# A change to a kernel

A Trainium2 kernel in Tile for eight cores. Each change is traced through the code before it is run; then its result is given, and at the end why.

## The inputs

From the reference program:

~~~python
D_MODEL = 2048
BATCH = 1
SEQ = 512
DEPTH = 2
GRID_W = 64
Q_BLOCK = 128
NORM_EPS = 1e-6
ROPE_THETA = 10000.0
NEG_INF = -1e30
A_HEADS = 8
A_DQK = 64
A_DV = 2 * A_DQK
A_WIDTH = A_HEADS * A_DV
B_HEADS = 8
B_NOPE = 128
B_ROPE = 64
B_DV = 128
B_Q_RANK = 768
B_KV_RANK = 512
B_WIDTH = B_HEADS * B_DV
C_HEADS = 8
C_DH = 128
C_WIDTH = C_HEADS * C_DH
NA_KH = 8
NA_KW = 16
D_HEADS = 8
D_KV_HEADS = 2
D_DH = 128
D_WIDTH = D_HEADS * D_DH
EVEN_SPLITS = (A_HEADS * 2 * A_DQK, A_HEADS * 2 * A_DQK, A_WIDTH, A_WIDTH,
               B_Q_RANK, B_KV_RANK, B_ROPE, B_WIDTH)
ODD_SPLITS = (C_WIDTH, C_WIDTH, C_WIDTH, C_WIDTH,
              D_HEADS * D_DH, D_KV_HEADS * D_DH, D_KV_HEADS * D_DH, D_WIDTH)
EVEN_IN = sum(EVEN_SPLITS)
ODD_IN = sum(ODD_SPLITS)
N_EVEN = (DEPTH + 1) // 2
N_ODD = DEPTH // 2
kernel_name = "hybrid_diffattn_mla_natten_axialgqa_encoder"
_drawn_inputs = setup_float32
def setup_float32(seed: int = 0) -> dict:
    key = jax.random.key(0)
    ks = jax.random.split(key, 20)
    def nrm(k, shape, scale):
        return jax.random.normal(k, shape, jnp.float32) * scale
    def gain(k, shape):
        return 1.0 + 0.02 * jax.random.normal(k, shape, jnp.float32)
    return {
        "x": nrm(ks[0], (BATCH, SEQ, D_MODEL), 1.0),
        "pre_norm": gain(ks[1], (DEPTH, D_MODEL)),
        "post_norm": gain(ks[2], (DEPTH, D_MODEL)),
        "even_w_in": nrm(ks[3], (N_EVEN, D_MODEL, EVEN_IN), D_MODEL ** -0.5),
        "even_w_out": nrm(ks[4], (N_EVEN, A_WIDTH + B_WIDTH, D_MODEL), (A_WIDTH + B_WIDTH) ** -0.5),
        "diff_lambda_q1": nrm(ks[5], (N_EVEN, A_DQK), 0.1),
        "diff_lambda_k1": nrm(ks[6], (N_EVEN, A_DQK), 0.1),
        "diff_lambda_q2": nrm(ks[7], (N_EVEN, A_DQK), 0.1),
        "diff_lambda_k2": nrm(ks[8], (N_EVEN, A_DQK), 0.1),
        "diff_subln": gain(ks[9], (N_EVEN, A_DV)),
        "mla_q_norm": gain(ks[10], (N_EVEN, B_Q_RANK)),
        "mla_w_uq": nrm(ks[11], (N_EVEN, B_Q_RANK, B_HEADS * (B_NOPE + B_ROPE)), B_Q_RANK ** -0.5),
        "mla_kv_norm": gain(ks[12], (N_EVEN, B_KV_RANK)),
        "mla_w_ukv": nrm(ks[13], (N_EVEN, B_KV_RANK, B_HEADS * (B_NOPE + B_DV)), B_KV_RANK ** -0.5),
        "odd_w_in": nrm(ks[14], (N_ODD, D_MODEL, ODD_IN), D_MODEL ** -0.5),
        "odd_w_out": nrm(ks[15], (N_ODD, C_WIDTH + D_WIDTH, D_MODEL), (C_WIDTH + D_WIDTH) ** -0.5),
        "na_rpb": nrm(ks[16], (N_ODD, C_HEADS, 2 * NA_KH - 1, 2 * NA_KW - 1), 0.1),
        "gqa_q_norm": gain(ks[17], (N_ODD, D_DH)),
        "gqa_k_norm": gain(ks[18], (N_ODD, D_DH)),
    }
def setup_float32(seed=0):
    import zlib
    import numpy as np
    out = dict(_drawn_inputs(seed))
    spreads = {}
    factors = {'diff_lambda_q1': 64.0,
     'mla_q_norm': 8.0,
     'mla_kv_norm': 8.0,
     'gqa_q_norm': 8.0,
     'gqa_k_norm': 8.0,
     'diff_lambda_k2': 3.291,
     'diff_subln': 5.172,
     'na_rpb': 6.976}
    for name, (base, spread) in spreads.items():
        noise = np.random.default_rng([zlib.crc32(name.encode()), seed]).standard_normal(out[name].shape)
        drawn = base * np.exp(spread * noise) if base else spread * noise
        out[name] = __import__('jax').numpy.asarray(drawn.astype(out[name].dtype))
    for name, factor in factors.items():
        out[name] = (out[name] * factor).astype(out[name].dtype)
    return out
def setup_inputs():
    return {k: jnp.asarray(v).astype(jnp.bfloat16) for k, v in setup_float32(0).items()}
~~~

## The kernel

This version passes the check below.

~~~python
import math
import numpy as np
from concourse import mybir, bass
F32 = mybir.dt.float32
F16 = mybir.dt.float16
BF = mybir.dt.bfloat16
ACTF = mybir.ActivationFunctionType
OP = mybir.AluOpType
AX = mybir.AxisListType
GROUPS = [list(range(8))]
NBANK = {"a": 4, "s": 2, "w": 1, "o": 1}
def input_shard_spec():
    c = ("core_a", "core_b", "hbm")
    return {
        "mla_w_uq": (None, None, c),
        "mla_w_ukv": (None, None, c),
        "na_rpb": (None, c, None, None),
    }
def _consts():
    p = np.arange(128)
    ident = np.eye(128, dtype=np.float32)
    selh = (p[:, None] % 64 == p[None, :] % 64).astype(np.float32)
    sel8 = np.zeros((128, 8), np.float32)
    for r in range(64):
        sel8[r, r % 8] = 1.0
    kc = np.arange(64)[None, :]
    cc = (p % 64)[:, None]
    c0 = np.clip(cc - 8, 0, 48)
    mask = np.where((kc >= c0) & (kc < c0 + 16), 3e38, -1e30).astype(np.float32)
    flip = np.zeros((128, 64), np.float32)
    flip[np.arange(64), 63 - np.arange(64)] = 1.0
    f32 = np.concatenate([ident, selh, sel8, mask, flip], 1)
    t = np.arange(512, dtype=np.float64)
    inv = 10000.0 ** (-np.arange(32, dtype=np.float64) / 32)
    ang = t[None, :] * inv[:, None]
    cos, sin = np.cos(ang), np.sin(ang)
    tq = np.concatenate([cos, cos, -sin, sin], 0) * 192.0 ** -0.5
    cosd = np.concatenate([cos] * 4, 0)
    sind = np.concatenate([sin] * 4, 0)
    al = -np.abs(p[:, None] + 384 - np.arange(896)[None, :]).astype(np.float64)
    dupi = np.zeros((128, 128))
    dupr = np.zeros((128, 128))
    for m in range(128):
        i = m % 64
        dupi[i, m] = 1.0
        if i < 32:
            dupr[i + 32, m] = -1.0
        else:
            dupr[i - 32, m] = 1.0
    row, col = t // 64, t % 64
    ar, ac = row[:, None] * inv[None, :], col[:, None] * inv[None, :]
    dcos = np.concatenate([np.cos(ar), np.cos(ar), np.cos(ac), np.cos(ac)], 1)
    dsin = np.concatenate([-np.sin(ar), np.sin(ar), -np.sin(ac), np.sin(ac)], 1)
    dcos = dcos.reshape(4, 128, 128).transpose(1, 0, 2).reshape(128, 512)
    dsin = dsin.reshape(4, 128, 128).transpose(1, 0, 2).reshape(128, 512)
    f16 = np.concatenate([al, dupi, dupr, tq, cosd, sind, dcos, dsin], 1).astype(np.float16)
    return np.ascontiguousarray(f32), np.ascontiguousarray(f16)
def kernel(tc, ins, outs):
    nc = tc.nc
    V, S, P, T = nc.vector, nc.scalar, nc.gpsimd, nc.tensor
    ds = bass.ds
    pid = nc.partition_id()
    cf32, cf16 = _consts()
    cf32_d = nc.inline_tensor(cf32, name="cf32")
    cf16_d = nc.inline_tensor(cf16, name="cf16")
    slopes_d = nc.inline_tensor(
        np.repeat((2.0 ** (-np.arange(1, 9))).astype(np.float32)[:, None], 128, 1), name="slopes"
    )
    dq = cf16[:, 1152 + 1536:].reshape(128, 2, 4, 128)
    dq_d = nc.inline_tensor(np.ascontiguousarray(dq.transpose(2, 0, 1, 3)), name="dquart")
    NOSYNC = mybir.DependencyInfo(mybir.DependencyClass.NoSync, mybir.DependencyReason.DATA)
    SYNC = mybir.DependencyInfo(mybir.DependencyClass.Sync, mybir.DependencyReason.DATA)
    x = ins["x"]
    W0, W1 = ins["even_w_in"], ins["odd_w_in"]
    out = outs[0]
    EPS = 1e-6
    from contextlib import ExitStack
    es = ExitStack()
    with es:
        cp = es.enter_context(tc.sbuf_pool(name="cp", bufs=1))
        wp = es.enter_context(tc.sbuf_pool(name="wp", bufs=1))
        tp = es.enter_context(tc.sbuf_pool(name="tp", bufs=2))
        ps = es.enter_context(tc.psum_pool(name="ps", bufs=8))
        def bank(dt=F32, tag="w"):
            return ps.tile([128, 512 if dt == F32 else 1024], dt, name="bank" + tag, tag=tag, bufs=NBANK[tag])
        def after(ins_, other):
            tc.add_manual_dep(ins_.ins, other.ins.name, SYNC, reason="load pacing")
        xo = cp.tile([128, 1024], BF, name="xo", tag="xo")
        gpre1 = cp.tile([128, 1024], BF, name="gpre1", tag="gpre1")
        c32 = cp.tile([128, 392], F32, name="c32")
        for h in range(2):
            nc.sync.dma_start(out=xo[h * 64:(h + 1) * 64, :], in_=x[0, ds(pid * 64, 64), h * 1024:(h + 1) * 1024])
        S.dma_start(out=c32[:], in_=cf32_d[:, :])
        for h in range(2):
            S.dma_start(out=gpre1[h * 64:(h + 1) * 64, :],
                        in_=ins["pre_norm"][0:1, h * 1024:(h + 1) * 1024].broadcast_to([64, 1024]))
        def wcol(W, off, n):
            return W[0, :, ds(off, n)].rearrange("(k p) c -> p k c", p=128)
        wcv = wp.tile([128, 16, 168], BF, name="wcv")
        wva = wp.tile([128, 16, 128], BF, name="wva")
        wqk = wp.tile([128, 16, 256], BF, name="wqk", tag="wqk")
        wg = wp.tile([128, 16, 256], BF, name="wg", tag="wg")
        nc.sync.dma_start(out=wcv[:, :, 0:96], in_=wcol(W0, pid * 96 + 4096, 96))
        nc.sync.dma_start(out=wcv[:, :, 96:160], in_=wcol(W0, pid * 64 + 4864, 64))
        nc.sync.dma_start(out=wcv[:, :, 160:168], in_=wcol(W0, pid * 8 + 5376, 8))
        paced = []
        def load(t_, src):
            paced.append(nc.sync.dma_start(out=t_, in_=src))
            return paced[-1]
        smalls = []
        def small_load(t_, src):
            smalls.append(nc.sync.dma_start(out=t_, in_=src))
        ld_k = load(wqk[:, :, 128:256], wcol(W0, pid * 128 + 1024, 128))
        gcv = cp.tile([128, 160], BF, name="gcv")
        nc.sync.dma_start(out=gcv[:, 0:96], in_=ins["mla_q_norm"][0:1, ds(pid * 96, 96)].broadcast_to([128, 96]))
        nc.sync.dma_start(out=gcv[:, 96:160], in_=ins["mla_kv_norm"][0:1, ds(pid * 64, 64)].broadcast_to([128, 64]))
        slope = cp.tile([128, 1], F32, name="slope")
        nc.sync.dma_start(out=slope[:], in_=slopes_d[ds(pid, 1), :].rearrange("o p -> p o"))
        lam4 = cp.tile([128, 4, 64], BF, name="lam4")
        for i, nme in enumerate(("diff_lambda_q1", "diff_lambda_k1", "diff_lambda_q2", "diff_lambda_k2")):
            nc.sync.dma_start(out=lam4[:, i, :], in_=ins[nme][0:1, :].broadcast_to([128, 64]))
        subln = cp.tile([128, 128], BF, name="subln")
        nc.sync.dma_start(out=subln[:], in_=ins["diff_subln"][0:1, :].broadcast_to([128, 128]))
        c16 = cp.tile([128, cf16.shape[1]], F16, name="c16")
        nc.sync.dma_start(out=c16[:, 0:896], in_=cf16_d[:, 0:896])
        ld_q = load(wqk[:, :, 0:128], wcol(W0, pid * 128, 128))
        load(wva[:], wcol(W0, pid * 128 + 2048, 128))
        load(wg[:, :, 0:128], wcol(W0, pid * 128 + 3072, 128))
        ld_c = load(c16[:, 896:2688], cf16_d[:, 896:2688])
        ld_gb = load(wg[:, :, 128:256], wcol(W0, pid * 128 + 5440, 128))
        wukv = wp.tile([128, 4, 256], BF, name="wukv")
        load(wukv[:], ins["mla_w_ukv"][0, :, :].rearrange("(p k) c -> p k c", k=4))
        wuq = wp.tile([128, 6, 256], BF, name="wuq")
        uqv = ins["mla_w_uq"][0, :, :].rearrange("(p k) c -> p k c", k=6)
        load(wuq[:, :, 0:192], uqv)
        small_load(wuq[:, :, 192:224], uqv[:, :, 160:192])
        small_load(wuq[:, :, 224:256], uqv[:, :, 128:160])
        def wout(name, W, tag):
            w_ = wp.tile([128, 16, 256], BF, name=name, tag=tag)
            v_ = W[0, :, ds(pid * 256, 256)].rearrange("(k p) c -> p k c", p=128)
            for h in range(2):
                load(w_[:, h * 8:(h + 1) * 8, :], v_[:, h * 8:(h + 1) * 8, :])
            return w_
        wo1 = wout("wo1", ins["even_w_out"], "wo1")
        xr = cp.tile([128, 4, 256], BF, name="xr")
        small_load(xr[:], x[0, :, ds(pid * 256, 256)].rearrange("(t p) c -> p t c", p=128))
        gpost1 = cp.tile([128, 256], BF, name="gpost1")
        small_load(gpost1[:], ins["post_norm"][0:1, ds(pid * 256, 256)].broadcast_to([128, 256]))
        gpost2 = cp.tile([128, 256], BF, name="gpost2")
        small_load(gpost2[:], ins["post_norm"][1:2, ds(pid * 256, 256)].broadcast_to([128, 256]))
        g2row = cp.tile([2, 128], BF, name="g2row")
        small_load(g2row[:], ins["pre_norm"][1, ds(pid * 256, 256)].rearrange("(k p) -> k p", p=128))
        grp, qtr = pid // 4, pid % 4
        gkn = cp.tile([128, 2, 128], BF, name="gkn")
        small_load(gkn[:, 0, :], ins["gqa_q_norm"][0:1, :].broadcast_to([128, 128]))
        small_load(gkn[:, 1, :], ins["gqa_k_norm"][0:1, :].broadcast_to([128, 128]))
        dqt = cp.tile([128, 2, 128], F16, name="dqt")
        small_load(c16[:, 2688:3712], cf16_d[:, 2688:3712])
        small_load(dqt[:], dq_d[ds(qtr, 1), :, :, :].rearrange("o p a b -> p (o a) b"))
        w2v = wp.tile([128, 16, 256], BF, name="w2v")
        w2k = wp.tile([128, 16, 256], BF, name="w2k")
        w2c = wp.tile([128, 16, 256], BF, name="w2c")
        w2g = wp.tile([128, 16, 256], BF, name="w2g", tag="wg")
        load(w2v[:, :, 0:128], wcol(W1, pid * 128 + 2048, 128))
        load(w2v[:, :, 128:256], wcol(W1, pid * 128 + 4096, 128))
        load(w2k[:, :, 0:128], wcol(W1, grp * 128 + 5120, 128))
        load(w2k[:, :, 128:256], wcol(W1, grp * 128 + 5376, 128))
        load(w2c[:, :, 0:128], wcol(W1, pid * 128 + 1024, 128))
        load(w2c[:, :, 128:256], wcol(W1, pid * 128, 128))
        n_early = len(paced)
        load(w2g[:, :, 0:128], wcol(W1, pid * 128 + 3072, 128))
        load(w2g[:, :, 128:256], wcol(W1, pid * 128 + 5632, 128))
        wo2 = wout("wo2", ins["odd_w_out"], "wqk")
        for n, d in enumerate(paced):
            if n >= 4:
                after(d, paced[n - 2])
        warm = cp.tile([1, 2], F32, name="warm")
        V.memset(warm[:], 0.0)
        S.activation(warm[:], warm[:], ACTF.Exp)
        identf = c32[:, 0:128]
        selh = c32[:, 128:256]
        maskc = c32[:, 264:328]
        o_ = [0]
        def seg(n):
            a = o_[0]
            o_[0] += n
            return c16[:, a:a + n]
        alb, dupi, dupr, tq, cosd, sind, dcos, dsin = [seg(n) for n in (896, 128, 128, 512, 512, 512, 512, 512)]
        identh = cp.tile([128, 128], F16, name="identh")
        V.tensor_copy(identh[:], identf)
        mhalf = cp.tile([128, 8], F32, name="mhalf")
        P.memset(mhalf[:], -0.5)
        def powh(out_, in_, cols):
            P.tensor_tensor(out=out_, in0=in_, in1=mhalf[:, 0:cols], op=OP.pow)
        def rstd(out_, sum_, n, cols, eps=EPS):
            ms = tp.tile([128, 8], F32, name="ms", tag="ms")
            i_ = V.tensor_scalar(ms[:, 0:cols], sum_, 1.0 / n, eps, OP.mult, OP.add)
            powh(out_, ms[:, 0:cols], cols)
            return i_
        def gather(dst, src, pat, sem, **kw):
            return sem[0].remote_dma_broadcast_einops(dst, src, remote_sem=sem[1], repeat=pat, **kw)
        def gather1(pairs):
            with tc.collective(replica_groups=GROUPS, shared_outs=[p_[0] for p_ in pairs], sems=1) as cc:
                inc = 0
                for d_, s_, pat, kw in pairs:
                    inc += cc.remote_dma_broadcast_einops(d_, s_, remote_sem=cc.sems[0], repeat=pat, **kw)
                cc.wait_inc(cc.sems[0], inc, acquire=[p_[0] for p_ in pairs])
        ssx = cp.tile([128, 2], F32, name="ssx")
        junk = tp.tile([128, 512], F16, name="junk", tag="junk")
        S.activation(junk[:], xo[:, 0:512], ACTF.Square, accum_out=ssx[:, 0:1])
        junkv = tp.tile([128, 512], F16, name="junkv", tag="junkv")
        V.tensor_tensor_reduce(out=junkv[:], in0=xo[:, 512:1024], in1=xo[:, 512:1024], scale=1.0, scalar=0.0,
                               op0=OP.mult, op1=OP.add, accum_out=ssx[:, 1:2])
        pr_ = bank()
        for i in range(2):
            T.matmul(pr_[:, 0:1], selh, ssx[:, i:i + 1], start=(i == 0), stop=(i == 1))
        r0 = cp.tile([128, 1], F32, name="r0")
        rstd(r0[:], pr_[:, 0:1], 2048, 1)
        h16 = cp.tile([128, 1024], F16, name="h16", tag="h16")
        hs = cp.tile([128, 4, 64, 4], F16, name="hs", tag="hs")
        HT = wp.tile([128, 4, 8, 64, 4], F16, name="HT", tag="HT")
        for i in range(4):
            csl = slice(i * 256, (i + 1) * 256)
            last_h = V.scalar_tensor_tensor(out=h16[:, csl], in0=xo[:, csl], scalar=r0[:], in1=gpre1[:, csl], op0=OP.mult, op1=OP.mult)
            hp = bank(F16, tag="swso"[i])
            for j in range(2):
                T.transpose(hp[:, j * 128:(j + 1) * 128], h16[:, (2 * i + j) * 128:(2 * i + j + 1) * 128], identh[:])
            last_hs = S.activation(hs[:, i, :, :].rearrange("p t k -> p k t"),
                         hp[:, 0:256].rearrange("p (k t) -> p k t", k=4), ACTF.Copy)
        with tc.collective(replica_groups=GROUPS, shared_outs=[HT[:]], sems=4) as cc:
            incs = []
            for i in range(4):
                incs.append(cc.remote_dma_broadcast_einops(
                    HT[:, i, :, :, :], hs[:, i, :, :], remote_sem=cc.sems[i], repeat="R p t k -> S p R t k"))
            for i in range(4):
                cc.wait_inc(cc.sems[i], incs[i], acquire=[HT[:, i, :, :, :]])
        last_send = nc.cur_bb.bb.instructions[-1]
        for ins_ in reversed(nc.cur_bb.bb.instructions):
            if type(ins_).__name__.startswith("InstRemoteDMABroadcast"):
                last_send = ins_
                break
        def wkt(i, c):
            return (c % 2) * 8 + 2 * i + c // 2
        latp = [bank(tag="a") for _ in range(2)]
        first_mm = None
        for i in range(4):
            for c in range(4):
                st, sp = (i + c == 0), (i + c == 6)
                wk = wkt(i, c)
                for t in range(4):
                    mm = T.matmul(latp[t // 2][:, (t % 2) * 168:(t % 2) * 168 + 168], HT[:, i, 2 * t:2 * t + 2, :, c],
                                  wcv[:, wk, :], start=st and t % 2 == 0, stop=sp and t % 2 == 1)
                    if first_mm is None:
                        first_mm = mm
        after(ld_k, last_hs)
        const_es = ExitStack()
        const_es.enter_context(tc.issue_after(last_h.ins))
        const_es.enter_context(tc.issue_after(last_hs.ins))
        const_es.enter_context(tc.issue_after(last_send))
        pad = cp.tile([16, 127], BF, name="pad")
        P.memset(pad[:], 0.0)
        P.dma_start(out=pad[0:15, 48:79], in_=ins["na_rpb"][0, 0, :, :])
        pad_d = nc.dram_tensor("rpb_pad", [16, 127], BF)
        P.dma_start(out=pad_d[:, :], in_=pad[:])
        tt = cp.tile([64, 17, 64], BF, name="tt")
        P.memset(tt[:], 0.0)
        a0 = pad_d[0:15, 0:64]
        P.dma_start(out=tt[:, 1:16, :], in_=bass.AP(a0.tensor, a0.offset, [[1, 64], [127, 15], [1, 64]]))
        lj = tp.tile([128, 64], F32, name="lj")
        lsum = cp.tile([128, 2], F32, name="lsum")
        for i in range(2):
            V.tensor_tensor_reduce(out=lj[:], in0=lam4[:, 2 * i, :], in1=lam4[:, 2 * i + 1, :], scale=1.0, scalar=0.0,
                                   op0=OP.mult, op1=OP.add, accum_out=lsum[:, i:i + 1])
        lexp = cp.tile([128, 2], F32, name="lexp")
        S.activation(lexp[:], lsum[:], ACTF.Exp)
        lam_init = 0.8 - 0.6 * math.exp(0.0)
        nlam = cp.tile([128, 1], F32, name="nlam")
        V.tensor_sub(nlam[:], lexp[:, 1:2], lexp[:, 0:1])
        V.tensor_scalar_add(nlam[:], nlam[:], -lam_init)
        irho = cp.tile([128, 1], F32, name="irho")
        V.tensor_scalar(irho[:], nlam[:], -1.0, None, OP.mult)
        V.tensor_tensor(out=irho[:], in0=irho[:], in1=nlam[:], op=OP.max)
        V.tensor_scalar_max(irho[:], irho[:], 1.0)
        V.reciprocal(irho[:], irho[:])
        lrs = cp.tile([128, 2], F32, name="lrs")
        V.tensor_copy(lrs[:, 0:1], irho[:])
        V.tensor_tensor(out=lrs[:, 1:2], in0=nlam[:], in1=irho[:], op=OP.mult)
        epsr = cp.tile([128, 1], F32, name="epsr")
        V.tensor_scalar(epsr[:], irho[:], irho[:], EPS, OP.mult, OP.mult)
        alt = cp.tile([128, 896], F16, name="alt")
        V.tensor_scalar(alt[:], alb, slope[:, 0:1], None, OP.mult)
        sublg = cp.tile([128, 128], F32, name="sublg")
        V.tensor_scalar_mul(sublg[:], subln[:], 0.5 * (1.0 - lam_init))
        const_es.close()
        def proj_T(w, n0):
            pp = bank(tag="a")
            for i in range(4):
                for c in range(4):
                    T.matmul(pp[:], w[:, wkt(i, c), n0:n0 + 128], HT[:, i, :, :, c], start=(i + c == 0), stop=(i + c == 6))
            return pp
        def proj_tok(w, n0):
            pp = bank(tag="a")
            for t in range(4):
                for i in range(4):
                    for c in range(4):
                        T.matmul(pp[:, t * 128:(t + 1) * 128], HT[:, i, 2 * t:2 * t + 2, :, c], w[:, wkt(i, c), n0:n0 + 128],
                                 start=(i + c == 0), stop=(i + c == 6))
            return pp
        def gate(pg, name):
            th = tp.tile([128, 512], F16, name="th" + name, tag="th")
            S.activation(th[:], pg[:], ACTF.Tanh, scale=0.5)
            u = cp.tile([128, 512], F16, name="u" + name)
            V.scalar_tensor_tensor(out=u[:], in0=th[:], scalar=1.0, in1=pg[:], op0=OP.add, op1=OP.mult)
            return u
        ssum = cp.tile([128, 8], F32, name="ssum")
        def latv(t, a, b):
            return latp[t // 2][:, (t % 2) * 168 + a:(t % 2) * 168 + b]
        for t in range(4):
            junk = tp.tile([128, 512], F16, name="junk", tag="junk")
            S.activation(junk[:, 0:96], latv(t, 0, 96), ACTF.Square, accum_out=ssum[:, t:t + 1])
            S.activation(junk[:, 96:160], latv(t, 96, 160), ACTF.Square, accum_out=ssum[:, 4 + t:5 + t])
        sg1 = cp.tile([128, 8, 8], F32, name="sg1")
        gather1([(sg1[:], ssum[:], "R p c -> S p R c", {})])
        tot = cp.tile([128, 8], F32, name="tot")
        ld_tot = V.tensor_reduce(out=tot[:], in_=sg1[:].rearrange("p r c -> p c r"), axis=AX.X, op=OP.add)
        for w, n in ((0, 768), (1, 512)):
            V.tensor_scalar(tot[:, 4 * w:4 * w + 4], tot[:, 4 * w:4 * w + 4], 1.0 / n, EPS, OP.mult, OP.add)
        rq = cp.tile([128, 8], F32, name="rq")
        powh(rq[:], tot[:], 8)
        cx = cp.tile([128, 4, 168], F16, name="cx")
        for t in range(4):
            S.activation(cx[:, t, 160:168], latv(t, 160, 168), ACTF.Copy)
            V.scalar_tensor_tensor(out=cx[:, t, 0:96], in0=latv(t, 0, 96), scalar=rq[:, t:t + 1], in1=gcv[:, 0:96],
                                   op0=OP.mult, op1=OP.mult)
            V.scalar_tensor_tensor(out=cx[:, t, 96:160], in0=latv(t, 96, 160), scalar=rq[:, 4 + t:5 + t],
                                   in1=gcv[:, 96:160], op0=OP.mult, op1=OP.mult)
        pq, pk = bank(F16), bank(F16, tag="a")
        for t in range(4):
            tsl = slice(t * 128, (t + 1) * 128)
            T.transpose(pq[0:96, tsl], cx[:, t, 0:96], identh[:])
            T.transpose(pk[0:72, tsl], cx[:, t, 96:168], identh[:])
        cqs = cp.tile([96, 512], F16, name="cqs")
        cks = cp.tile([72, 512], F16, name="cks")
        after(ld_c, ld_tot)
        for d in smalls:
            after(d, ld_tot)
        after(ld_gb, V.tensor_copy(cqs[:], pq[0:96, 0:512]))
        S.activation(cks[:], pk[0:72, 0:512], ACTF.Copy)
        cq = cp.tile([128, 6, 512], F16, name="cq", tag="cq")
        ckv = cp.tile([128, 4, 512], F16, name="ckv", tag="ckv")
        krg = cp.tile([64, 512], F16, name="krg")
        gather1([(krg[:], cks[64:72, :], "R j t -> S (R j) t", {}),
                 (ckv[:], cks[0:64, :], "R (j k) t -> S (R j) k t", dict(sizes=dict(k=4))),
                 (cq[:], cqs[:], "R (j k) t -> S (R j) k t", dict(sizes=dict(k=6)))])
        kT = cp.tile([128, 512], F16, name="kT")
        V.tensor_copy(kT[:], proj_T(wqk, 128)[:])
        qT = cp.tile([128, 512], F16, name="qT")
        S.activation(qT[:], proj_T(wqk, 0)[:], ACTF.Copy, scale=0.125)
        vA = cp.tile([128, 4, 128], F16, name="vA")
        V.tensor_copy(vA[:].rearrange("p t c -> p (t c)"), proj_tok(wva, 0)[:])
        with tc.high_priority(offset=-90):
            uA = gate(proj_tok(wg, 0), "A")
        uAg = cp.tile([128, 4, 128], F16, name="uAg")
        V.tensor_tensor(out=uAg[:], in0=uA[:].rearrange("p (t c) -> p t c", t=4),
                        in1=sublg[:].unsqueeze(1).to_broadcast([128, 4, 128]), op=OP.mult)
        ogA = cp.tile([128, 512], F16, name="ogA")
        sA = [dict() for _ in range(4)]
        def a_scores(t):
            tsl = slice(t * 128, (t + 1) * 128)
            mx = tp.tile([128, 2], F32, name="mx", tag="mx")
            sm = tp.tile([128, 2], F32, name="sm", tag="sm")
            pr = []
            for m in range(2):
                pS = bank(tag="s")
                T.matmul(pS[:], qT[m * 64:(m + 1) * 64, tsl], kT[m * 64:(m + 1) * 64, :], start=True, stop=True)
                sb = tp.tile([128, 512], F32, name="sS", tag="sS%d" % m)
                V.tensor_tensor_reduce(out=sb[:], in0=pS[:], in1=alt[:, 384 - 128 * t:896 - 128 * t], scale=-1.0,
                                       scalar=3e38, op0=OP.add, op1=OP.min, accum_out=mx[:, m:m + 1])
                p_ = tp.tile([128, 512], F16, name="pA", tag="pA%d" % m)
                S.activation(p_[:], sb[:], ACTF.Exp, bias=mx[:, m:m + 1], scale=-1.0, accum_out=sm[:, m:m + 1])
                pr.append(p_)
            rs = tp.tile([128, 2], F32, name="rs", tag="rs")
            V.reciprocal(rs[:], sm[:])
            dg = tp.tile([128, 2, 128], F16, name="dgA", tag="dgA")
            for m in range(2):
                V.tensor_scalar(dg[:, m, :], identh[:], rs[:, m:m + 1], lrs[:, m:m + 1], OP.mult, OP.mult)
            sA[t].update(pr=pr, dg=dg)
        def a_weights(t):
            pr, dg = sA[t]["pr"], sA[t]["dg"]
            pW = bank()
            for kt in range(4):
                for m in range(2):
                    T.matmul(pW[:, kt * 128:(kt + 1) * 128], pr[m][:, kt * 128:(kt + 1) * 128], dg[:, m, :],
                             start=(m == 0), stop=(m == 1))
            wT = tp.tile([128, 512], F16, name="wT", tag="wT")
            S.activation(wT[:], pW[:], ACTF.Copy)
            sA[t].update(wT=wT)
        def a_values(t):
            wT = sA[t]["wT"]
            po = bank(tag="o")
            for kt in range(4):
                T.matmul(po[:, 0:128], wT[:, kt * 128:(kt + 1) * 128], vA[:, kt, :], start=(kt == 0), stop=(kt == 3))
            so = tp.tile([128, 1], F32, name="so", tag="so")
            junk = tp.tile([128, 512], F16, name="junk", tag="junk")
            S.activation(junk[:, 0:128], po[:, 0:128], ACTF.Square, accum_out=so[:])
            ro = tp.tile([128, 1], F32, name="ro", tag="ro")
            rstd(ro[:], so[:], 128, 1, eps=epsr[:, 0:1])
            og = tp.tile([128, 128], F16, name="og", tag="og")
            V.scalar_tensor_tensor(out=og[:], in0=po[:, 0:128], scalar=ro[:], in1=uAg[:, t, :], op0=OP.mult, op1=OP.mult)
            sA[t].update(og=og)
        def a_out(t):
            pt = bank(F16)
            T.transpose(pt[:, 0:128], sA[t]["og"][:], identh[:])
            V.tensor_copy(ogA[:, t * 128:(t + 1) * 128], pt[:, 0:128])
        OTA = wp.tile([128, 8, 512], F16, name="OTA", tag="OTA")
        def attn_T(name, smm, v, uT, bias=None):
            og_ = cp.tile([128, 512], F16, name="og" + name)
            d_ = [dict() for _ in range(4)]
            po_ = [None]
            def scores(t):
                pS = bank(tag="s")
                smm(t, pS)
                mx = tp.tile([128, 2], F32, name="mx" + name, tag="mx")
                sm = tp.tile([128, 2], F32, name="sm" + name, tag="sm")
                p_ = tp.tile([128, 512], F16, name="p" + name, tag="pA%d" % (t % 2))
                if bias is not None:
                    sb = tp.tile([128, 512], F32, name="sS" + name, tag="sS%d" % (t % 2))
                    V.tensor_tensor_reduce(out=sb[:], in0=pS[:], in1=bias(t), scale=-1.0, scalar=3e38, op0=OP.add,
                                           op1=OP.min, accum_out=mx[:, 0:1])
                    S.activation(p_[:], sb[:], ACTF.Exp, bias=mx[:, 0:1], scale=-1.0, accum_out=sm[:, 0:1])
                else:
                    V.reduce_max(mx[:, 0:1], pS[:], AX.X, negate=True)
                    S.activation(p_[:], pS[:], ACTF.Exp, bias=mx[:, 0:1], accum_out=sm[:, 0:1])
                V.reciprocal(sm[:, 1:2], sm[:, 0:1])
                dg = tp.tile([128, 128], F16, name="dg" + name, tag="dg" + name)
                V.tensor_scalar(dg[:], identh[:], sm[:, 1:2], 0.5, OP.mult, OP.mult)
                d_[t].update(p=p_, dg=dg)
            def weights(t):
                p_, dg = d_[t]["p"], d_[t]["dg"]
                pT = bank()
                for kt in range(4):
                    T.matmul(pT[:, kt * 128:(kt + 1) * 128], p_[:, kt * 128:(kt + 1) * 128], dg[:], start=True, stop=True)
                wT = tp.tile([128, 512], F16, name="wT" + name, tag="wT")
                if t % 2 == 0:
                    S.activation(wT[:], pT[:], ACTF.Copy)
                else:
                    V.tensor_copy(wT[:], pT[:])
                d_[t].update(wT=wT)
            def values(t):
                wT = d_[t]["wT"]
                if t % 2 == 0:
                    po_[0] = bank(tag="o")
                o0 = (t % 2) * 128
                for kt in range(4):
                    T.matmul(po_[0][:, o0:o0 + 128], v(kt), wT[:, kt * 128:(kt + 1) * 128], start=(kt == 0), stop=(kt == 3))
                if t % 2 == 1:
                    h2 = slice((t // 2) * 256, (t // 2) * 256 + 256)
                    V.tensor_tensor(out=og_[:, h2], in0=po_[0][:, 0:256], in1=uT[:, h2], op=OP.mult)
            return og_, (scores, weights, values)
        def pipeline(tasks, hooks):
            depth = max(len(st_) for st_, _ in tasks)
            for step in range(len(tasks) + depth - 1):
                if step in hooks:
                    hooks[step]()
                for j in range(depth):
                    n = step - j
                    if 0 <= n < len(tasks) and j < len(tasks[n][0]):
                        tasks[n][0][j](tasks[n][1])
        a_stages = (a_scores, a_weights, a_values, a_out)
        with tc.high_priority(offset=-250):
            uB = gate(proj_T(wg, 128), "B")
        pipeline([(a_stages, t) for t in range(4)], {})
        gather1([(OTA[:], ogA[:], "R p t -> S p R t", {})])
        pkn = bank(tag="a")
        for k in range(4):
            T.matmul(pkn[:], wukv[:, k, 0:128], ckv[:, k, :], start=(k == 0), stop=(k == 3))
        kn = cp.tile([128, 512], F16, name="kn")
        V.tensor_copy(kn[:], pkn[:])
        pv = bank(tag="a")
        for t in range(4):
            for k in range(4):
                T.matmul(pv[:, t * 128:(t + 1) * 128], ckv[:, k, t * 128:(t + 1) * 128], wukv[:, k, 128:256],
                         start=(k == 0), stop=(k == 3))
        vB = cp.tile([128, 4, 128], F16, name="vB")
        S.activation(vB[:].rearrange("p t c -> p (t c)"), pv[:], ACTF.Copy)
        pk1, pk2 = bank(tag="a"), bank(tag="a")
        T.matmul(pk1[:], dupi[0:64, :], krg[:], start=True, stop=True)
        T.matmul(pk2[:], dupr[0:64, :], krg[:], start=True, stop=True)
        kr1 = cp.tile([128, 512], F32, name="kr1", tag="xo")
        kr2 = cp.tile([128, 512], F32, name="kr2", tag="gpre1")
        V.tensor_tensor(out=kr1[:], in0=pk1[:], in1=cosd, op=OP.mult)
        V.tensor_tensor(out=kr2[:], in0=pk2[:], in1=sind, op=OP.mult)
        kpe = cp.tile([128, 512], F16, name="kpe")
        V.tensor_tensor(out=kpe[:], in0=kr1[:], in1=kr2[:], op=OP.add)
        pqn = bank(tag="a")
        for k in range(6):
            T.matmul(pqn[:], wuq[:, k, 0:128], cq[:, k, :], start=(k == 0), stop=(k == 5))
        qn = cp.tile([128, 512], F16, name="qn")
        S.activation(qn[:], pqn[:], ACTF.Copy, scale=192.0 ** -0.5)
        pqp = bank(tag="a")
        for k in range(6):
            T.matmul(pqp[:], wuq[:, k, 128:256], cq[:, k, :], start=(k == 0), stop=(k == 5))
        qp = cp.tile([128, 512], F16, name="qp")
        V.tensor_tensor(out=qp[:], in0=pqp[:], in1=tq, op=OP.mult)
        def smm_b(t, pS):
            T.matmul(pS[:], qn[:, t * 128:(t + 1) * 128], kn[:], start=True, stop=False)
            T.matmul(pS[:], qp[:, t * 128:(t + 1) * 128], kpe[:], start=False, stop=True)
        ogB, b_stages = attn_T("B", smm_b, lambda kt: vB[:, kt, :], uB)
        pipeline([(b_stages, t) for t in range(4)], {})
        OTB = wp.tile([128, 8, 512], F16, name="OTB", tag="OTB")
        gather1([(OTB[:], ogB[:], "R p t -> S p R t", {})])
        def out_proj(O1, O2, wo):
            pm = [bank(tag="a") for _ in range(4)]
            for hi, (O_, w0) in enumerate((O1, O2)):
                for t in range(4):
                    for r in range(8):
                        T.matmul(pm[t][:, 0:256], O_[:, r, t * 128:(t + 1) * 128], wo[:, w0 + r, :],
                                 start=(hi == 0 and r == 0), stop=(hi == 1 and r == 7))
            return [p_[:, 0:256] for p_ in pm]
        st1 = cp.tile([128, 16], F32, name="st1")
        for t in range(4):
            junkv = tp.tile([128, 512], F16, name="junkv", tag="junkv")
            V.tensor_tensor_reduce(out=junkv[:, 0:256], in0=xr[:, t, :], in1=xr[:, t, :], scale=1.0, scalar=0.0,
                                   op0=OP.mult, op1=OP.add, accum_out=st1[:, 12 + t:13 + t])
        g2p = cp.tile([128, 2], F32, name="g2p")
        identb = cp.tile([2, 2], BF, name="identb")
        V.tensor_copy(identb[:], c32[0:2, 0:2])
        gp = bank(BF)
        T.transpose(gp[:, 0:2], g2row[:, :], identb[:])
        V.tensor_copy(g2p[:], gp[:, 0:2])
        flipb = cp.tile([64, 64], BF, name="flipb")
        V.tensor_copy(flipb[:], c32[0:64, 328:392])
        ttm = cp.tile([128, 16, 64], BF, name="ttm")
        for h in range(2):
            pt_ = bank()
            for par in range(2):
                T.matmul(pt_[par * 64:(par + 1) * 64, :], flipb[:],
                         tt[:, 1 - par + 8 * h:9 - par + 8 * h, :], start=True, stop=True)
            V.tensor_tensor(out=ttm[:, 8 * h:8 * h + 8, :], in0=pt_[:].rearrange("p (a b) -> p a b", a=8),
                            in1=maskc.unsqueeze(1).to_broadcast([128, 8, 64]), op=OP.min)
        pm = out_proj((OTA, 0), (OTB, 8), wo1)
        mg = cp.tile([128, 4, 256], F32, name="mg", tag="mg")
        for t in range(4):
            junk = tp.tile([128, 512], F16, name="junk", tag="junk")
            S.activation(junk[:, 0:256], pm[t], ACTF.Square, accum_out=st1[:, t:t + 1])
            V.tensor_tensor(out=mg[:, t, :], in0=pm[t], in1=gpost1[:], op=OP.mult)
            junk = tp.tile([128, 512], F16, name="junk", tag="junk")
            S.activation(junk[:, 0:256], mg[:, t, :], ACTF.Square, accum_out=st1[:, 4 + t:5 + t])
            junkv = tp.tile([128, 256], F32, name="junkf", tag="junkf")
            V.tensor_tensor_reduce(out=junkv[:, 0:256], in0=mg[:, t, :], in1=xr[:, t, :], scale=1.0, scalar=0.0,
                                   op0=OP.mult, op1=OP.add, accum_out=st1[:, 8 + t:9 + t])
        sg2 = cp.tile([128, 8, 16], F32, name="sg2")
        gather1([(sg2[:], st1[:], "R p c -> S p R c", {})])
        tt2 = cp.tile([128, 16], F32, name="tt2")
        V.tensor_reduce(out=tt2[:], in_=sg2[:].rearrange("p r c -> p c r"), axis=AX.X, op=OP.add)
        rm = cp.tile([128, 4], F32, name="rm")
        rstd(rm[:], tt2[:, 0:4], 2048, 4)
        q1 = cp.tile([128, 4], F32, name="q1")
        V.tensor_tensor(out=q1[:], in0=tt2[:, 4:8], in1=rm[:], op=OP.mult)
        V.scalar_tensor_tensor(out=q1[:], in0=tt2[:, 8:12], scalar=2.0, in1=q1[:], op0=OP.mult, op1=OP.add)
        V.tensor_tensor(out=q1[:], in0=q1[:], in1=rm[:], op=OP.mult)
        V.tensor_tensor(out=q1[:], in0=q1[:], in1=tt2[:, 12:16], op=OP.add)
        r2 = cp.tile([128, 4], F32, name="r2")
        ms2_ = rstd(r2[:], q1[:], 2048, 4)
        x1 = cp.tile([128, 4, 256], F32, name="x1")
        h2_ = cp.tile([128, 4, 256], F16, name="h2_", tag="h16")
        hs2 = cp.tile([128, 4, 2, 128], F16, name="hs2", tag="hs")
        HT2 = wp.tile([128, 4, 8, 2, 128], F16, name="HT2", tag="HT")
        for t in range(4):
            xi = V.scalar_tensor_tensor(out=x1[:, t, :], in0=mg[:, t, :], scalar=rm[:, t:t + 1], in1=xr[:, t, :], op0=OP.mult, op1=OP.add)
            tc.add_manual_dep(xi.ins, ms2_.ins.name, NOSYNC, reason="the norm chain first")
        for t in range(4):
            S.activation(h2_[:, t, :], x1[:, t, :], ACTF.Copy, scale=r2[:, t:t + 1])
            hp = bank(F16, tag="swso"[t])
            for k in range(2):
                T.transpose(hp[:, k * 128:(k + 1) * 128], h2_[:, t, k * 128:(k + 1) * 128], identh[:])
            V.tensor_tensor(out=hs2[:, t, :, :], in0=hp[:, 0:256].rearrange("p (k t) -> p k t", k=2),
                            in1=g2p[:].unsqueeze(2).to_broadcast([128, 2, 128]), op=OP.mult)
        with tc.collective(replica_groups=GROUPS, shared_outs=[HT2[:]], sems=4) as cc:
            incs = []
            for t in range(4):
                incs.append(cc.remote_dma_broadcast_einops(
                    HT2[:, t, :, :, :], hs2[:, t, :, :], remote_sem=cc.sems[t], repeat="R p k t -> S p R k t"))
            for t in range(4):
                cc.wait_inc(cc.sems[t], incs[t], acquire=[HT2[:, t, :, :, :]])
        KS = [(k // 2, k % 2, k) for k in range(16)]
        pvq = [bank(tag="a") for _ in range(2)]
        first2 = None
        def vq_tile(t):
            for r, kk, k in KS:
                mm_ = T.matmul(pvq[t // 2][:, (t % 2) * 256:(t % 2) * 256 + 256], HT2[:, t, r, kk, :], w2v[:, k, :],
                               start=(k == 0), stop=(k == 15))
            return mm_
        for t in range(4):
            mm2 = vq_tile(t)
            if t == 0:
                after(paced[n_early], mm2)
        hq = cp.tile([128, 16, 128], F16, name="hq", tag="cq")
        V.tensor_copy(hq[:], HT2[:, ds(qtr, 1), :, :, :].rearrange("p o r k t -> p (o r k) t"))
        pkv = bank(tag="a")
        for r, kk, k in KS:
            T.matmul(pkv[:, 0:256], hq[:, k, :], w2k[:, k, :], start=(k == 0), stop=(k == 15))
        def swap32(ap):
            return ap.rearrange("p (g b c) -> p g b c", b=2, c=32)
        def rope_tok(dst, src, cosT, sinT, n, name):
            rt = tp.tile([128, 512], F16, name="rt" + name, tag="rt")
            sv, sn, rv = swap32(src), swap32(sinT), swap32(rt[:, 0:n])
            V.tensor_tensor(out=rv[:, :, 0, :], in0=sv[:, :, 1, :], in1=sn[:, :, 0, :], op=OP.mult)
            V.tensor_tensor(out=rv[:, :, 1, :], in0=sv[:, :, 0, :], in1=sn[:, :, 1, :], op=OP.mult)
            r3 = tp.tile([128, 512], F16, name="r3" + name, tag="r3")
            V.tensor_tensor(out=r3[:, 0:n], in0=src, in1=cosT, op=OP.mult)
            V.tensor_tensor(out=dst, in0=r3[:, 0:n], in1=rt[:, 0:n], op=OP.add)
        kvs = cp.tile([128, 256], F16, name="kvs")
        ssk = tp.tile([128, 1], F32, name="ssk")
        junk = tp.tile([128, 512], F16, name="junk", tag="junk")
        S.activation(junk[:, 0:128], pkv[:, 0:128], ACTF.Square, accum_out=ssk[:])
        rk = cp.tile([128, 1], F32, name="rk")
        rstd(rk[:], ssk[:], 128, 1)
        kg = tp.tile([128, 512], F16, name="kg", tag="kg")
        V.scalar_tensor_tensor(out=kg[:, 0:128], in0=pkv[:, 0:128], scalar=rk[:], in1=gkn[:, 1, :], op0=OP.mult, op1=OP.mult)
        kro = tp.tile([128, 512], F16, name="kro", tag="kro")
        rope_tok(kro[:, 0:128], kg[:, 0:128], dqt[:, 0, :], dqt[:, 1, :], 128, "k")
        S.activation(kvs[:, 128:256], pkv[:, 128:256], ACTF.Copy)
        pkT = bank(F16)
        T.transpose(pkT[:, 0:128], kro[:, 0:128], identh[:])
        S.activation(kvs[:, 0:128], pkT[:, 0:128], ACTF.Copy)
        kvg = cp.tile([128, 8, 256], F16, name="kvg", tag="ckv")
        gather1([(kvg[:], kvs[:], "R p c -> S p R c", {})])
        kvd = cp.tile([128, 4, 256], F16, name="kvd")
        V.tensor_copy(kvd[:], kvg[:, ds(grp * 4, 4), :])
        vC = cp.tile([128, 4, 128], F16, name="vC")
        ssq = cp.tile([128, 4], F32, name="ssq")
        rqd = cp.tile([128, 4], F32, name="rqd")
        qg = tp.tile([128, 512], F16, name="qg", tag="kg")
        for b in range(2):
            bv = pvq[b][:].rearrange("p (t c) -> p t c", t=2)
            S.activation(vC[:, 2 * b:2 * b + 2, :], bv[:, :, 0:128], ACTF.Copy)
            for t in (2 * b, 2 * b + 1):
                junk = tp.tile([128, 512], F16, name="junk", tag="junk")
                S.activation(junk[:, 0:128], bv[:, t % 2, 128:256], ACTF.Square, accum_out=ssq[:, t:t + 1])
        mq = tp.tile([128, 8], F32, name="mq", tag="ms")
        V.tensor_scalar(mq[:, 0:4], ssq[:], 1.0, 128.0 * EPS, OP.mult, OP.add)
        powh(rqd[:], mq[:, 0:4], 4)
        for t in range(4):
            V.scalar_tensor_tensor(out=qg[:, t * 128:(t + 1) * 128], in0=pvq[t // 2][:, (t % 2) * 256 + 128:(t % 2) * 256 + 256],
                                   scalar=rqd[:, t:t + 1], in1=gkn[:, 0, :], op0=OP.mult, op1=OP.mult)
        qro = tp.tile([128, 512], F16, name="qro", tag="kro")
        rope_tok(qro[:], qg[:], dcos, dsin, 512, "q")
        qdp = bank(F16)
        for t in range(4):
            T.transpose(qdp[:, t * 128:(t + 1) * 128], qro[:, t * 128:(t + 1) * 128], identh[:])
        qd = cp.tile([128, 512], F16, name="qd")
        V.tensor_copy(qd[:], qdp[:, 0:512])
        def proj2_T(w, n0):
            pp = bank(tag="a")
            for r, kk, k in KS:
                T.matmul(pp[:], w[:, k, n0:n0 + 128], HT2[:, :, r, kk, :], start=(k == 0), stop=(k == 15))
            return pp
        with tc.high_priority(offset=-200):
            uD = gate(proj2_T(w2g, 128), "D")
        def smm_d(t, pS):
            T.matmul(pS[:], qd[:, t * 128:(t + 1) * 128], kvd[:, :, 0:128], start=True, stop=True)
        ogD, d_stages = attn_T("D", smm_d, lambda kt: kvd[:, kt, 128:256], uD)
        OTD = wp.tile([128, 8, 512], F16, name="OTD", tag="OTA")
        kc = cp.tile([128, 512], F16, name="kc")
        S.activation(kc[:], proj2_T(w2c, 0)[:], ACTF.Copy)
        qc = cp.tile([128, 512], F16, name="qc")
        S.activation(qc[:], proj2_T(w2c, 128)[:], ACTF.Copy, scale=128.0 ** -0.5)
        with tc.high_priority(offset=-120):
            uC = gate(proj2_T(w2g, 0), "C")
        def smm_c(t, pS):
            T.matmul(pS[:], qc[:, t * 128:(t + 1) * 128], kc[:], start=True, stop=True)
        ogC, c_stages = attn_T("C", smm_c, lambda kt: vC[:, kt, :], uC,
                     bias=lambda t: ttm[:, 7 - 2 * t:15 - 2 * t, :].rearrange("p a b -> p (a b)"))
        OTC = wp.tile([128, 8, 512], F16, name="OTC", tag="OTB")
        pipeline([(d_stages, t) for t in range(4)] + [(c_stages, t) for t in range(4)],
                 {6: lambda: gather1([(OTD[:], ogD[:], "R p t -> S p R t", {})])})
        gather1([(OTC[:], ogC[:], "R p t -> S p R t", {})])
        pm = out_proj((OTD, 8), (OTC, 0), wo2)
        mg2 = cp.tile([128, 4, 256], F32, name="mg2", tag="mg")
        st2 = cp.tile([128, 4], F32, name="st2")
        for t in range(4):
            junk = tp.tile([128, 512], F16, name="junk", tag="junk")
            S.activation(junk[:, 0:256], pm[t], ACTF.Square, accum_out=st2[:, t:t + 1])
            V.tensor_tensor(out=mg2[:, t, :], in0=pm[t], in1=gpost2[:], op=OP.mult)
        sg3 = cp.tile([128, 8, 4], F32, name="sg3")
        gather1([(sg3[:], st2[:], "R p c -> S p R c", {})])
        tt3 = cp.tile([128, 4], F32, name="tt3")
        V.tensor_reduce(out=tt3[:], in_=sg3[:].rearrange("p r c -> p c r"), axis=AX.X, op=OP.add)
        rm2 = cp.tile([128, 4], F32, name="rm2")
        rstd(rm2[:], tt3[:], 2048, 4)
        y = cp.tile([128, 4, 256], BF, name="y")
        Y = wp.tile([128, 4, 8, 256], BF, name="Y", tag="HT")
        for t in range(4):
            V.scalar_tensor_tensor(out=y[:, t, :], in0=mg2[:, t, :], scalar=rm2[:, t:t + 1], in1=x1[:, t, :], op0=OP.mult, op1=OP.add)
        with tc.collective(replica_groups=GROUPS, shared_outs=[Y[:]], sems=4) as cc:
            incs = []
            for t in range(4):
                incs.append(cc.remote_dma_broadcast_einops(Y[:, t, :, :], y[:, t, :], remote_sem=cc.sems[t],
                                                           repeat="R p c -> S p R c"))
            for t in range(4):
                cc.wait_inc(cc.sems[t], incs[t], acquire=[Y[:, t, :, :]])
        for t in range(4):
            nc.sync.dma_start(out=out[0, t * 128:(t + 1) * 128, :], in_=Y[:, t, :, :].rearrange("p r c -> p (r c)"))
~~~

## The check

Each version is built for the chip and then run in the instruction-level simulator with its race detector on. The run must end, and the outputs must be finite and agree with the reference within bounds. A version can fail by a data race, a semaphore race, a deadlock, NaN or inf, wrong values, a read of memory that it has not written, or a refusal by the build. The simulator fills memory that was never written with NaN and refuses most reads of bytes that still belong to an earlier tile. Tile gives a tile its slot at its first write; tiles of one tag take their slots in the order in which the code first writes them, while other ready work may be reordered; a deadlock over slots is found when the kernel is built.

## Change 1, to the kernel above

~~~diff
--- before.py
+++ after.py
@@ -96,6 +96,10 @@
                         in_=ins["pre_norm"][0:1, h * 1024:(h + 1) * 1024].broadcast_to([64, 1024]))
         def wcol(W, off, n):
             return W[0, :, ds(off, n)].rearrange("(k p) c -> p k c", p=128)
+        pad = cp.tile([16, 127], BF, name="pad")
+        V.memset(pad[:], 0.0)
+        tt = cp.tile([64, 17, 64], BF, name="tt")
+        P.memset(tt[:], 0.0)
         wcv = wp.tile([128, 16, 168], BF, name="wcv")
         wva = wp.tile([128, 16, 128], BF, name="wva")
         wqk = wp.tile([128, 16, 256], BF, name="wqk", tag="wqk")
@@ -111,6 +115,7 @@
         def small_load(t_, src):
             smalls.append(nc.sync.dma_start(out=t_, in_=src))
         ld_k = load(wqk[:, :, 128:256], wcol(W0, pid * 128 + 1024, 128))
+        nc.sync.dma_start(out=pad[0:15, 48:79], in_=ins["na_rpb"][0, 0, :, :])
         gcv = cp.tile([128, 160], BF, name="gcv")
         nc.sync.dma_start(out=gcv[:, 0:96], in_=ins["mla_q_norm"][0:1, ds(pid * 96, 96)].broadcast_to([128, 96]))
         nc.sync.dma_start(out=gcv[:, 96:160], in_=ins["mla_kv_norm"][0:1, ds(pid * 64, 64)].broadcast_to([128, 64]))
@@ -126,6 +131,8 @@
         ld_q = load(wqk[:, :, 0:128], wcol(W0, pid * 128, 128))
         load(wva[:], wcol(W0, pid * 128 + 2048, 128))
         load(wg[:, :, 0:128], wcol(W0, pid * 128 + 3072, 128))
+        pad_d = nc.dram_tensor("rpb_pad", [16, 127], BF)
+        ld_pad = nc.sync.dma_start(out=pad_d[:, :], in_=pad[:])
         ld_c = load(c16[:, 896:2688], cf16_d[:, 896:2688])
         ld_gb = load(wg[:, :, 128:256], wcol(W0, pid * 128 + 5440, 128))
         wukv = wp.tile([128, 4, 256], BF, name="wukv")
@@ -135,6 +142,8 @@
         load(wuq[:, :, 0:192], uqv)
         small_load(wuq[:, :, 192:224], uqv[:, :, 160:192])
         small_load(wuq[:, :, 224:256], uqv[:, :, 128:160])
+        a0 = pad_d[0:15, 0:64]
+        small_load(tt[:, 1:16, :], bass.AP(a0.tensor, a0.offset, [[1, 64], [127, 15], [1, 64]]))
         def wout(name, W, tag):
             w_ = wp.tile([128, 16, 256], BF, name=name, tag=tag)
             v_ = W[0, :, ds(pid * 256, 256)].rearrange("(k p) c -> p k c", p=128)
@@ -234,11 +243,6 @@
                     HT[:, i, :, :, :], hs[:, i, :, :], remote_sem=cc.sems[i], repeat="R p t k -> S p R t k"))
             for i in range(4):
                 cc.wait_inc(cc.sems[i], incs[i], acquire=[HT[:, i, :, :, :]])
-        last_send = nc.cur_bb.bb.instructions[-1]
-        for ins_ in reversed(nc.cur_bb.bb.instructions):
-            if type(ins_).__name__.startswith("InstRemoteDMABroadcast"):
-                last_send = ins_
-                break
         def wkt(i, c):
             return (c % 2) * 8 + 2 * i + c // 2
         latp = [bank(tag="a") for _ in range(2)]
@@ -256,16 +260,6 @@
         const_es = ExitStack()
         const_es.enter_context(tc.issue_after(last_h.ins))
         const_es.enter_context(tc.issue_after(last_hs.ins))
-        const_es.enter_context(tc.issue_after(last_send))
-        pad = cp.tile([16, 127], BF, name="pad")
-        P.memset(pad[:], 0.0)
-        P.dma_start(out=pad[0:15, 48:79], in_=ins["na_rpb"][0, 0, :, :])
-        pad_d = nc.dram_tensor("rpb_pad", [16, 127], BF)
-        P.dma_start(out=pad_d[:, :], in_=pad[:])
-        tt = cp.tile([64, 17, 64], BF, name="tt")
-        P.memset(tt[:], 0.0)
-        a0 = pad_d[0:15, 0:64]
-        P.dma_start(out=tt[:, 1:16, :], in_=bass.AP(a0.tensor, a0.offset, [[1, 64], [127, 15], [1, 64]]))
         lj = tp.tile([128, 64], F32, name="lj")
         lsum = cp.tile([128, 2], F32, name="lsum")
         for i in range(2):
@@ -292,11 +286,12 @@
         sublg = cp.tile([128, 128], F32, name="sublg")
         V.tensor_scalar_mul(sublg[:], subln[:], 0.5 * (1.0 - lam_init))
         const_es.close()
+        mms = []
         def proj_T(w, n0):
             pp = bank(tag="a")
             for i in range(4):
                 for c in range(4):
-                    T.matmul(pp[:], w[:, wkt(i, c), n0:n0 + 128], HT[:, i, :, :, c], start=(i + c == 0), stop=(i + c == 6))
+                    mms.append(T.matmul(pp[:], w[:, wkt(i, c), n0:n0 + 128], HT[:, i, :, :, c], start=(i + c == 0), stop=(i + c == 6)))
             return pp
         def proj_tok(w, n0):
             pp = bank(tag="a")
@@ -335,13 +330,15 @@
             V.scalar_tensor_tensor(out=cx[:, t, 96:160], in0=latv(t, 96, 160), scalar=rq[:, 4 + t:5 + t],
                                    in1=gcv[:, 96:160], op0=OP.mult, op1=OP.mult)
         pq, pk = bank(F16), bank(F16, tag="a")
+        lat_tr = []
         for t in range(4):
             tsl = slice(t * 128, (t + 1) * 128)
-            T.transpose(pq[0:96, tsl], cx[:, t, 0:96], identh[:])
-            T.transpose(pk[0:72, tsl], cx[:, t, 96:168], identh[:])
+            lat_tr.append(T.transpose(pq[0:96, tsl], cx[:, t, 0:96], identh[:]))
+            lat_tr.append(T.transpose(pk[0:72, tsl], cx[:, t, 96:168], identh[:]))
         cqs = cp.tile([96, 512], F16, name="cqs")
         cks = cp.tile([72, 512], F16, name="cks")
         after(ld_c, ld_tot)
+        after(ld_pad, ld_tot)
         for d in smalls:
             after(d, ld_tot)
         after(ld_gb, V.tensor_copy(cqs[:], pq[0:96, 0:512]))
@@ -356,6 +353,8 @@
         V.tensor_copy(kT[:], proj_T(wqk, 128)[:])
         qT = cp.tile([128, 512], F16, name="qT")
         S.activation(qT[:], proj_T(wqk, 0)[:], ACTF.Copy, scale=0.125)
+        for tr in lat_tr:
+            tc.add_manual_dep(tr.ins, mms[27].ins.name, NOSYNC, reason="projections while the norms are exchanged")
         vA = cp.tile([128, 4, 128], F16, name="vA")
         V.tensor_copy(vA[:].rearrange("p t c -> p (t c)"), proj_tok(wva, 0)[:])
         with tc.high_priority(offset=-90):
~~~

### Trace

1. Hunks in order.
   - Top: `pad` and `tt` are allocated early in `cp` (bufs 1). `V.memset(pad[:], 0.0)` moves from Pool to Vector, and `P.memset(tt[:], 0.0)` runs early.
   - After `ld_k`: the `na_rpb` load into `pad[0:15, 48:79]` goes to the sync queue.
   - After the wg load: the DRAM tensor `pad_d`, and `ld_pad` writes it from `pad`.
   - After wuq: `a0` and a `small_load` into `tt[:, 1:16, :]`.
   - The `last_send` search and its `issue_after` are removed, together with the old Pool block.
   - `mms` collects the `proj_T` matmuls, and `lat_tr` collects the eight transposes into `pq` (tag "w") and `pk` (tag "a").
   - `after(ld_pad, ld_tot)` is added.
   - A NoSync edge is added from `mms[27]` to each transpose in `lat_tr`.

2. `pad` and `tt`: who writes the bytes before each read? `pad` is [16,127]: the memset covers all of it, then the DMA writes rows 0..14, columns 48..78 (31 values, matching 2*16-1), and 15 rows match 2*8-1. `ld_pad` reads all of `pad`. Tile tracks the overlap memset → DMA → DMA, so each later access waits for the earlier one. The read `[[1, 64], [127, 15], [1, 64]]` has highest element 63 + 14*127 + 63 = 1904, under 16*127 = 2032. `tt` columns 0 and 16 come from the memset and 1..15 from the load. The reader is `tt[:, 1 - par + 8 * h:9 - par + 8 * h, :]`, which spans 0..16, all written.

3. Does the `tt` load see `pad_d` written? The access pattern is built on `a0.tensor`, the same handle that `ld_pad` writes, so the read after write is in the access history. The DMA page of the Trainium skill says that two DMAs on one queue are not ordered for data and that a completion wait is needed; Tile generates that wait from the dependence. The code order is write (`ld_pad`) and then read, so the edge points the right way.

4. Can `after(ld_pad, ld_tot)` close a loop on the sync queue? `ld_tot` needs `sg1`, which needs `ssum`, which needs `latp`, which needs `wcv` and `HT`. `wcv` is loaded ahead of `ld_pad`, and `HT` comes from `xo`, `gpre1`, `c32`. None of these comes from `ld_pad` or the smalls. What `mms` needs is `wqk`: `ld_k` waits on `last_hs`, and `ld_q` is `paced[1]`, without a pacing edge. Both stand ahead of `ld_pad`. No loop goes through these loads.

5. Removed `issue_after(last_send)`: which instructions lose an edge? It acts only on instructions of the engine of `last_send`. The block still holds Vector and Scalar work (`lj`, `lexp`, `alt`), which keep `last_h` and `last_hs`. `last_send` has no other use in the printed code. `lexp` reads `lsum`, written just before it. This was ordering for speed, not for data.

6. Operands of the moved memsets: Vector into bf16 SBUF and Pool into bf16 SBUF are both legal memories, and no PSUM is touched. The SBUF footprint is unchanged, since the same two tiles exist as before.

7. Which matmul is `mms[27]`? `proj_T(wqk, 128)` appends 4*4 = 16 entries, indices 0..15. `proj_T(wqk, 0)` appends 16..31. So index 27 is i = 2, c = 3 of the second projection, the q one. At the time of the `for tr in lat_tr` loop the list has 32 entries, so the index exists. The meaning is that every transpose is to be placed after q's twelfth matmul. All eight have the edge, `lat_tr[1]` included, which is the first write of `pk`.

8. Does this reversed order of TensorE work agree with the bank slots? `NBANK` gives tag "a" four banks. The tiles of tag "a", in the order the code first writes them:
   - `latp[0]`, `latp[1]`: matmuls of the latent projection;
   - `pk`: first written by `T.transpose(pk[0:72, tsl], ...)` at t = 0;
   - kT's `pp`: first written by `mms[0]`;
   - qT's `pp`: first written by `mms[16]`;
   - `proj_tok(wva, 0)`, and so on.
   
   Tile gives a slot at the first write, and within one tag the first writes keep code order. So `mms[0]` must come after the first transpose into `pk`, and `mms[16]` after `mms[0]`.

9. Follow it by hand. `latp[0]` and `latp[1]` take slots 0 and 1. The next tile due in tag "a" is `pk`. Its first write is `lat_tr[1]`, which the new edge holds until `mms[27]` is scheduled. `mms[27]` accumulates into qT's `pp`, after `mms[16]`. `mms[16]` is the first write of the fifth tile of the tag, which may not go ahead of the third. `mms[0]`, the fourth tile, is blocked in the same way. The cycle is: `lat_tr[1]` → needs `mms[27]` → needs `mms[16]` → needs `pk`'s first write → is `lat_tr[1]`.

10. Can a free slot rescue it? Two of the four banks are free at that point, and `latp` is released once the `cx` ops have read it, before any transpose. Capacity is therefore not the cause: with slots handed out in any order, kT and qT could use banks 2 and 3, and `pk` a bank released by `latp`. The order of first writes within the tag forbids that. Before the change the transposes had no such edge, so the same order was satisfiable: `pk`, then kT, then qT.

11. Would `pq` matter by itself? It has tag "w" with one bank. Its transposes also wait for `mms[27]`, but the projections use no "w" bank, and the next "w" user is `pW` in `a_weights`, later. The loop goes through `pk` alone.

12. Does NoSync soften the edge? It adds no semaphore, but it is an ordering edge that the scheduler draws at compile time, and the transpose and the matmul are both on TensorE. The order is still demanded, so the scheduler runs out of ready work on the tag.

13. Weighing. The moved table loads, the DRAM round trip and the dropped pacing edge all close. The new edges contradict the first-write order of tag "a" on every schedule, so the fault is met while the kernel is being built, before any value is computed. The forecast is a deadlock over the "a" slots found by the build. What doubt remains is whether the scheduler holds `mms[0]` behind `pk` as strictly as the stated rule says.

Verdict before the run: it deadlocks (chance of passing: 12 in 100).

### Result

The version deadlocked.

~~~text
concourse.bass_interp.DeadlockException: Deadlock detected!
Core 0, ins I-153, InstDMACopy from kernel.py::112 deadlocked waiting for instruction I-384, InstTensorCopy from kernel.py::344 to complete in instruction I-153
Core 0, ins I-157, InstDMACopy from kernel.py::112 deadlocked waiting for instruction I-153, InstDMACopy from kernel.py::112 to complete in instruction I-157
Core 0, ins I-162, InstDMACopy from kernel.py::112 deadlocked waiting for instruction I-153, InstDMACopy from kernel.py::112 to start in instruction I-162
Core 0, ins I-165, InstDMACopy from kernel.py::116 deadlocked waiting for instruction I-163, InstDMACopy from kernel.py::112 to start in instruction I-165
Core 0, ins I-167, InstDMACopy from kernel.py::116 deadlocked waiting for instruction I-165, InstDMACopy from kernel.py::116 to start in instruction I-167
Core 0, ins I-169, InstDMACopy from kernel.py::116 deadlocked waiting for instruction I-167, InstDMACopy from kernel.py::116 to start in instruction I-169
Core 0, ins I-177, InstDMACopy from kernel.py::116 deadlocked waiting for instruction I-171, InstDMACopy from concourse/kernel
~~~

## Trying a fix

Step 9 of the trace names the fault. The message shows its tail: I-153, ld_gb through line 112, waits for I-384, the cqs copy of line 344, whose transposes are held; I-157 waits for I-153. The rest is cut. Moving pk off tag "a" keeps the new edges.

~~~diff
--- before.py
+++ after.py
@@ -330,5 +330,5 @@
             V.scalar_tensor_tensor(out=cx[:, t, 96:160], in0=latv(t, 96, 160), scalar=rq[:, 4 + t:5 + t],
                                    in1=gcv[:, 96:160], op0=OP.mult, op1=OP.mult)
-        pq, pk = bank(F16), bank(F16, tag="a")
+        pq, pk = bank(F16), bank(F16, tag="s")
         lat_tr = []
         for t in range(4):
~~~

With pk in tag "s", kT and qT are the third and fourth tiles of "a" and fit its four banks, so mms[27] no longer needs a transpose. The next "s" tile is pS of a_scores, which needs qT anyway and finds a second bank. PSUM stays at 8 banks. The remaining risk is the rpb round trip through pad_d, now on the sync queue, which the deadlock may have hidden. Chance of passing: 84 in 100.

The patched version passed the check.

The run confirms that moving `pk` off tag "a" is enough, and that the round trip through `pad_d` hides no second fault from the check; the patched version was not run on a chip. The patch cures the fault and keeps the change whole. What it gives up is one "s" bank until `cks` is copied. Writing both `wqk` projections ahead of `pk` in the code is another place to mend, untested.

## Why change 1 failed

The case turns on the printed check's rule that tiles of one tag are first written in the order in which the code writes them. An added edge may not set an earlier tile's first write behind a later tile of that tag. The kernel before the change used tag "a" for `pk` as well, but had no edge from the projections to the transposes, so nothing opposed that order.

On a chip. The build stops while the instructions are being ordered, so no program exists and nothing reaches a chip.

The trace in hindsight. The forecast was right, by the right cause. Steps 8 and 9 decided it: the order of first writes in tag "a" set against the new edge. Step 7's counts hold: 27 - 16 = 11, so i = 2, c = 3.

One side claim in step 10 is false: `latp` is released "before any transpose". The t = 0 transposes read only `cx[:, 0, ...]`, while `latp[1]` is still read by the `cx` operations of t = 2 and 3, so no printed line orders the release ahead of every transpose. The step's conclusion, that capacity is not the cause, does not need it.

The result, with the patched version's change of one tag, settles step 13's doubt whether `mms[0]` is held behind `pk`. The trace named no second fault, and the passing run shows none.

To carry over. When an ordering edge is added, list in code order the first writes of each pool tag that the edge can reach, and check that it does not make an earlier tile's first write wait, directly or through other dependences, for a later tile's.
